# A change to a kernel

A Trainium2 kernel in Tile. Each change is traced through the code before it is run; then its result is given, and at the end why.

## The inputs

From the reference program:

~~~python
D_MODEL = 1024
BATCH = 1
SEQ = 1024
DEPTH = 1
DEC_BATCH = 8
DEC_SEQ = 16
PAST_LEN = 2048
CHUNK = 64
HEAD_DIM = 64
H_A = 8
H_B = 8
W_A = H_A * HEAD_DIM
W_B = H_B * HEAD_DIM
BAND_CHUNKS = 8
BAND_PAST = BAND_CHUNKS * CHUNK
BAND_LEN = BAND_PAST + CHUNK
MAX_REL = 128
Q_BLOCK = 128
PLE_DIM = 256
PEER_HEADS = 8
PEER_DK = 128
N_KEYS = 128
N_EXPERTS = N_KEYS * N_KEYS
PEER_TOPK = 16
PEER_TOKEN_BLOCK = 256
RMS_EPS = 1e-6
FORGET_BIAS_INIT = 3.0
IN_W = 3 * W_A + H_A + 3 * W_B + 2 * D_MODEL
IN_SPLITS = [int(s) for s in np.cumsum([W_A, W_A, W_A, H_A, W_B, W_B, W_B, D_MODEL])]
kernel_name = "fox_chunkband_peer_streaming_encoder"
~~~

The reference program's inputs, by name, type and shape:

~~~text
x_prompt: float32 [1, 1024, 1024]
x_sample: float32 [8, 16, 1024]
cache_a_k: float32 [1, 8, 2048, 8, 64]
cache_a_v: float32 [1, 8, 2048, 8, 64]
cache_a_logf: float32 [1, 8, 2048, 8]
cache_b_k: float32 [1, 8, 512, 8, 64]
cache_b_v: float32 [1, 8, 512, 8, 64]
p_prompt: float32 [1, 1, 1024, 256]
p_sample: float32 [1, 8, 16, 256]
g_mix: float32 [1, 1024]
w_in: float32 [1, 1024, 5128]
b_f: float32 [1, 8]
qn_a: float32 [1, 64]
kn_a: float32 [1, 64]
qn_b: float32 [1, 64]
kn_b: float32 [1, 64]
rel_bias_b: float32 [1, 8, 257]
w_up_a: float32 [1, 512, 1024]
w_up_b: float32 [1, 512, 1024]
w_out: float32 [1, 1024, 1024]
g_ffn: float32 [1, 1024]
peer_wq: float32 [1, 1024, 1024]
peer_subkeys: float32 [1, 8, 2, 128, 64]
peer_u: float32 [1, 16384, 1024]
peer_v: float32 [1, 16384, 1024]
g_ple: float32 [1, 1024]
w_ple_gate: float32 [1, 1024, 1024]
w_ple_proj: float32 [1, 256, 1024]
~~~

## The kernel

This version passes the check below. Parts that the changes do not touch are left out, as marked.

~~~python
from contextlib import ExitStack
from collections import deque
import concourse.bass as bass
import concourse.tile as tile
from concourse import mybir
from concourse.masks import make_identity
F32 = mybir.dt.float32
F32R = mybir.dt.float32r
BF = mybir.dt.bfloat16
I32 = mybir.dt.int32
U32 = mybir.dt.uint32
AF = mybir.ActivationFunctionType
OP = mybir.AluOpType
AX = mybir.AxisListType
PSUM = bass.MemoryType.PSUM
P = 128
D = 1024
NT = 9
# ... lines 19 to 26 left out
SM = 6
PB = (2, 2)
SETUP = -1500
SC = (16, 10, 8)
NH = (6, 5, 5)
RING = 5
GD = 2
# ... lines 34 to 42 stand in the diff
    nc = tc.nc
    top = ExitStack()
    def pool(stack, name, bufs=1, **kw):
        return stack.enter_context(tc.tile_pool(name=name, bufs=bufs, reuse_waits="tile", **kw))
    const = pool(top, "const")
    dram = pool(top, "dram", space=bass.MemoryType.DRAM)
    psb = psz = pss = psv = None
    wide = [0]
    def psum(stack, nb, nz, ns, w, nv=0):
        nonlocal psb, psz, pss, psv
# ... lines 53 to 55 left out
        psv = pool(stack, f"psv{nb}{nz}{w}", nv, space=PSUM) if nv else None
# ... lines 57 to 60 left out
    gat = steps = None
    def bank(name, w=512):
        return psb.tile([P, 512], F32, tag="b1", name=name)
    def zbank(name):
        return psz.tile([P, 512], F32, tag="z", name=name)
    def abank(name, i):
        return (zbank if i % 2 == 0 else bank)(name)
    def evac(out, in_):
        nc.scalar.copy(out, in_)
    ident = const.tile([P, P], F32, name="ident")
    make_identity(nc, ident)
    ident_b = const.tile([P, P], BF, name="ident_b")
    nc.vector.tensor_copy(ident_b, ident)
# ... lines 74 to 86 left out
    def const_loads():
        nc.sync.dma_start(qn, I["qn"])
        nc.vector.tensor_scalar(qn, qn, -0.125, None, op0=OP.mult)
        nc.sync.dma_start(kn, I["kn"].rearrange("(o a) c -> o a c", o=1).broadcast_to([P, 2, P]))
        nc.sync.dma_start(bfv, I["b_f"].rearrange("(o a) -> o a", o=1).broadcast_to([P, 8]))
        nc.sync.dma_start(rb0, I["rb0"].rearrange("(o a) -> o a", o=1).broadcast_to([P, 8]))
# ... lines 93 to 95 left out
    fr = ExitStack()
# ... lines 97 to 161 left out
    def wload(src, nk, w, name, extra=None, eng=None):
# ... lines 163 to 177 left out
    def mm3(out, lh, ll, ws, a=0, b=None, first=True, last=True):
        nk = len(ws)
        for k, (wh, wl) in enumerate(ws):
# ... lines 181 to 188 left out
    def transposed(aT, row, s0, name, scale=None):
# ... lines 190 to 203 left out
    def norm_phase(g, tiles, aT):
        rs = ExitStack()
        row = pool(rs, f"row{g}", 2, **({"side": "right"} if g == 0 else {}))
        xs = []
        for t in tiles:
            xs.append(row.tile([P, D], F32, tag="x", name=f"x{t}", bufs=len(tiles) if g == 0 else 2))
# ... lines 210 to 215 left out
        for n, t in enumerate(tiles):
# ... lines 217 to 221 left out
            nc.vector.scalar_tensor_tensor(sq, x, r, gm, op0=OP.mult, op1=OP.mult)
            transposed(aT, sq, n * P, f"n1{t}")
        rs.close()
    def attention_phase(g, tiles, aT, yT):
        st = ExitStack()
# ... lines 227 to 236 left out
        if dec is not None:
            with tc.high_priority(offset=SETUP):
# ... lines 239 to 242 left out
        def load_unit(u):
            br = u // 4
            ws = wload(I["wu"][u], 8, 384, f"wu{g}{u}", extra=I["wfl"] if u == UNITS[0] else None,
# ... lines 246 to 255 left out
            if br == 1:
                Dn = at.tile([P, 2, 256], F32, tag="Dn", name=f"Dn{g}{u}")
                nc.sync.dma_start(Dn, I["biasP"][u - 4])
                for h in range(2):
                    hh = 2 * (u - 4) + h
                    nc.vector.tensor_scalar(Dn[:, h, :], Dn[:, h, :], rb0[:, hh:hh + 1], -1.0,
                                            op0=OP.subtract, op1=OP.mult)
                    nc.vector.memset(Dn[0:64, h, 192:256], BIG)
            return ws, kT, vU, Dn
        def project(u, n, t, ws, kT, vU, Dn):
# ... lines 266 to 270 left out
            if u == UNITS[0]:
                nc.vector.tensor_tensor(fl[:, n, :], z[:, 384:392], bfv, op=OP.add)
            kq = at.tile([P, 256], F32, tag="kq", name=f"kq{nm}", bufs=3 if TS in tiles else 2)
            ss = small.tile([P, 8], F32, tag="ss", name=f"ssz{nm}")
            for h in range(4):
                nc.scalar.activation(kq[:, 64 * h:64 * h + 64], z[:, 64 * h:64 * h + 64], AF.Square, accum_out=ss[:, h:h + 1])
            r = rstd_of(ss[:, 0:4], 64, 4, f"kq{nm}")
            nc.vector.tensor_tensor(kq.rearrange("p (h c) -> p h c", h=4), z[:, 0:256].rearrange("p (h c) -> p h c", h=4),
# ... lines 279 to 285 stand in the diff
            elif t >= 4:
                rows = slice((t - 4) * P, (t - 3) * P)
                ko, vo, cu = O["kB"], O["vB"], u - 4
            else:
                ko = None
            if ko is not None:
                nc.sync.dma_start(ko[rows, cu * P:(cu + 1) * P], kq[:, 0:P])
                nc.sync.dma_start(vo[rows, cu * P:(cu + 1) * P], vt)
            tp = bank(f"tp{nm}")
            nc.tensor.transpose(tp[:, 0:P], kq[:, 0:P], ident)
            nc.tensor.transpose(tp[:, P:2 * P], kq[:, P:2 * P], ident)
            qp = at.tile([P, 2, P], F32, tag="qp", name=f"qp{nm}", bufs=2 * nts if TS in tiles else nts + 1)
            nc.gpsimd.memset(qp, 0.0)
            if t == TS:
                kTs = at.tile([P, P], F32, tag="kTs", name=f"kTs{nm}")
                nc.scalar.copy(kTs, tp[:, 0:P])
                q4 = qp.rearrange("p a c -> p (a c)").rearrange("p (b h i) -> p b h i", b=8, h=2)
                for h in range(2):
                    s = slice(64 * h, 64 * h + 64)
                    nc.scalar.activation(q4[s, :, h, :], tp[s, P:2 * P].rearrange("p (b i) -> p b i", i=16),
                                         AF.Copy, scale=qn[s, br:br + 1])
                pending.append(decode(u, br, qp, kTs, vU[:, slot[TS], :], n, at, dec, yT))
            else:
                nc.scalar.copy(kT[:, t * P:(t + 1) * P], tp[:, 0:P])
                for h in range(2):
                    s = slice(64 * h, 64 * h + 64)
                    nc.scalar.activation(qp[s, h, :], tp[s, P:2 * P], AF.Copy, scale=qn[s, br:br + 1])
                if g < len(GROUPS) - 1:
                    nc.sync.dma_start(kT_d[u, :, t * P:(t + 1) * P], kT[:, t * P:(t + 1) * P])
                    nc.sync.dma_start(v_d[u, :, t, :], vt)
                pending.append([lambda: prompt(g, u, br, t, n, qp, kT, vU, Dn, at, yT)])
# ... lines 317 to 322 left out
        last = []
        for u in UNITS:
            unit = load_unit(u)
            pending.clear()
            for n, t in enumerate(tiles):
                project(u, n, t, *unit)
                if u != UNITS[0]:
                    for f in last[n]:
                        f()
            last = order(list(pending))
            if u == UNITS[0]:
                logf(g, tiles, fl, at, dec)
        for l in last:
# ... lines 336 to 338 left out
    def logf(g, tiles, fl, at, dec):
# ... lines 340 to 345 left out
        nc.scalar.activation(u_, u_, AF.Exp, scale=-1.0)
# ... lines 347 to 386 left out
        if TS in tiles:
            i = tiles.index(TS)
            nc.sync.dma_start(lf_d, lT[0:8, i, :])
            cs = dec.tile([P, 2176], F32, tag="N", name="cs")
# ... lines 391 to 393 left out
            nc.vector.tensor_tensor_scan(cs[:, 0:2064], ones.broadcast_to([P, 2064]), cs[:, 0:2064], 0.0, op0=OP.mult, op1=OP.add)
            cS = dec.tile([P, 2064], F32R, name="cS", bufs=1)
            nc.scalar.copy(cS, cs[:, 0:2064])
            nc.vector.tensor_tensor(cS[64:128, :], cs[64:128, 0:2064], cS[64:128, :].bitcast(F32), op=OP.subtract)
            logf.cS = cS
    pmax = [0]
    def softmax_rows(N, n, nmin, at, name):
        p = at.tile([P, pmax[0]], F32, tag="p", name=f"p{name}", bufs=PB[pmax[0] > 512])
        sm = small.tile([P, 2], F32, tag="sm", name=f"sm{name}")
        nc.scalar.activation(p[:, 0:n], N, AF.Exp, bias=nmin, scale=-1.0, accum_out=sm[:, 0:1])
# ... lines 404 to 406 left out
    def prompt(g, u, br, t, n, qp, kT, vU, Dn, at, yT):
        nm = f"{g}{u}{t}"
        nk = t + 1 if br == 0 else min(t, 4) + 1
        k0 = t + 1 - nk
        W = nk * P
        po = bank(f"po{nm}")
        both = W <= 512 and wide[0] == 1024
        for h in range(2):
            if h == 0 or not both:
                N2 = sbank(f"N{nm}{h}")
            N = N2[:, 512 * h:512 * h + 512] if both else N2
            for c0 in range(0, W, 512):
                c1 = min(W, c0 + 512)
                last = c1 == W
                rhs = kT[:, k0 * P + c0:k0 * P + c1]
                if br == 0:
                    nc.tensor.matmul(N[:, c0:c1], qp[:, h, :], rhs, start=True, stop=False)
                    nc.tensor.matmul(N[:, c0:c1], sel_p[:, 2 * u + h:2 * u + h + 1].broadcast_to([P, P]), cP[:, c0:c1], start=False, stop=not last)
                    if last:
                        nc.tensor.matmul(N[:, W - P:W], ident_b, m_diag, start=False, stop=True)
                else:
                    corner = nk == 5 and c0 == 0
# ... lines 429 to 432 left out
            if br == 0:
                nc.vector.tensor_reduce(mn[:, 0:1], N[:, 0:W], axis=AX.X, op=OP.min)
                m = mn[:, 0:1]
            else:
                v = min(256, W)
                if W > v:
                    nc.vector.tensor_reduce(mn[:, 0:1], N[:, 0:W - v], axis=AX.X, op=OP.min)
                nc.vector.tensor_tensor_reduce(N[:, W - v:W], N[:, W - v:W], Dn[:, h, 256 - v:256], 1.0,
                                               mn[:, 0:1] if W > v else 3.0e38, OP.add, OP.min, mn[:, 1:2])
# ... lines 442 to 444 left out
            for j0 in range(0, nk, 4):
                j1 = min(nk, j0 + 4)
                ps = bank(f"pt{nm}{h}{j0}")
                for j in range(j0, j1):
                    nc.tensor.transpose(ps[:, (j - j0) * P:(j - j0 + 1) * P], p[:, j * P:(j + 1) * P], ident)
                evac(pT[:, j0:j1, :], ps[:, 0:(j1 - j0) * P].rearrange("p (j c) -> p j c", c=P))
# ... lines 451 to 456 stand in the diff
        L = 2048 if br == 0 else 512
        nj = L // P
        nk = nj + 1
        W = L + P
        q3 = qp.rearrange("p a c -> p (a c)").rearrange("p (b q) -> p b q", b=8)
        state = {}
        def scores(s):
            nm = f"d{u}{s}"
            N = dec.tile([P, 2176], F32, tag="N", name=f"N{nm}")
            mn = small.tile([P, 8], F32, tag="mnd", name=f"mn{nm}", bufs=2)
            kc = []
            for b4 in range(4):
                b = 4 * s + b4
                if br == 0:
                    parts = []
                    for q in range(4):
                        kt = dec.tile([P, 512], F32, tag="kc", name=f"kc{nm}{b4}{q}", bufs=KC)
                        nc.sync.dma_start(kt, I["kA"][b, uu, :, q * 512:(q + 1) * 512])
                        parts.append(kt)
                else:
                    kt = dec.tile([P, 512], F32, tag="kc", name=f"kc{nm}{b4}", bufs=KC)
                    nc.sync.dma_start(kt, I["kB"][b, uu])
                    parts = [kt]
                kc.append(parts)
            if br == 1:
                bs = dec.tile([P, 528], F32, tag="bs", name=f"bs{nm}", bufs=1)
                for b4 in range(4):
                    nc.sync.dma_start(bs[32 * b4:32 * b4 + 32, :], I["biasS"][2 * uu:2 * uu + 2].rearrange("h i c -> (h i) c"))
            nch = L // 512
            for q in range(nch + 1):
# ... lines 487 to 500 left out
                if br == 0:
                    nc.scalar.copy(N[:, q * 512:q * 512 + w], ps)
                    nc.vector.tensor_reduce(mn[:, q:q + 1], ps, axis=AX.X, op=OP.min)
                else:
# ... lines 505 to 507 left out
                    else:
                        nc.vector.tensor_tensor(o.rearrange("p (b j) -> p b j", j=16), ps.rearrange("p (b j) -> p b j", j=16),
                                                bs[:, 512:528].unsqueeze(1).broadcast_to([P, 8, 16]), op=OP.subtract)
                        nc.vector.tensor_reduce(mn[:, 0:1], N[:, 0:W], axis=AX.X, op=OP.min)
# ... lines 512 to 514 left out
            nc.scalar.activation(N[:, 0:W], N[:, 0:W], AF.Exp, bias=mn[:, 6:7] if br == 0 else mn[:, 0:1],
                                 scale=-1.0, accum_out=sm[:, 0:1])
            nc.vector.reciprocal(sm[:, 1:2], sm[:, 0:1])
            state[s] = (N, sm)
        def outputs(s):
# ... lines 520 to 522 left out
            for j0 in range(0, nk, 4):
                j1 = min(nk, j0 + 4)
                ps = bank(f"pt{nm}{j0}")
                for j in range(j0, j1):
                    nc.tensor.transpose(ps[:, (j - j0) * P:(j - j0 + 1) * P], N[:, j * P:(j + 1) * P], ident)
                evac(pT[:, j0:j1, :], ps[:, 0:(j1 - j0) * P].rearrange("p (j c) -> p j c", c=P))
            po = bank(f"po{nm}")
            for j0 in range(0, nk, 4):
                vcs = []
                for b4 in range(4):
                    if j0 == nj:
                        vcs.append(None)
                        continue
                    vc = dec.tile([P, 4, P], F32, tag="kc", name=f"vc{nm}{b4}{j0}", bufs=KC)
                    nc.sync.dma_start(vc, I["vA" if br == 0 else "vB"][4 * s + b4, uu, :, j0:j0 + 4, :])
                    vcs.append(vc)
                for j in range(j0, min(nk, j0 + 4)):
                    for b4 in range(4):
                        rhs = vcs[b4][:, j - j0, :] if j < nj else vU
                        nc.tensor.matmul(po[32 * b4:32 * b4 + 32, 0:P], pT[:, j, 32 * b4:32 * b4 + 32], rhs,
                                         start=j == 0, stop=j == nk - 1)
            ob = dec.tile([P, P], F32, tag="ob", name=f"ob{nm}")
            nc.scalar.mul(ob, po[:, 0:P], sm[:, 1:2])
            yd = bank(f"yd{nm}")
            nc.tensor.transpose(yd[:, 0:P], ob, ident)
            for h in range(2):
                src = yd[64 * h:64 * h + 64, 0:P].rearrange("p (b h i) -> p b h i", b=4, h=2)[:, :, h, :]
                dst = yT[64 * h:64 * h + 64, u, n * P + 64 * s:n * P + 64 * s + 64].rearrange("p (b i) -> p b i", i=16)
                nc.scalar.copy(dst, src)
        return [lambda: scores(0), lambda: scores(1), lambda: outputs(0), lambda: outputs(1)]
    h1_d = [dram.tile([P, D], F32, name=f"h1_d{t}") for t in range(NT)]
    n2_d = [dram.tile([P, D], F32, name=f"n2_d{t}") for t in range(NT)]
    rt_d = [dram.tile([3, P, P], F32, name=f"rt_d{t}") for t in range(NT)]
    DT = list(DENSE)
    TD = len(DT) * P
    NC = TD // 32
    G_d = dram.tile([NC, P, P, 32], F32, name="G_d")
    h2_d = [dram.tile([P, D], F32, name=f"h2_d{t}") for t in range(NT)]
    ge_d = dram.tile([len(PRE), P, TD], F32, name="ge_d")
    def merge_phase(g, tiles, ym, aT, yT):
        st = ExitStack()
        aTh, aTl = aT
        mr = pool(st, f"mr{g}", 1, side="right")
        m1 = ExitStack()
# ... lines 567 to 569 left out
        mrow = [mr.tile([P, D], F32, name=f"mr{g}{n}", bufs=1) for n in range(nts)]
        for cg in range(2):
            cs = slice(cg * 512, cg * 512 + 512)
            for br in range(2):
                ws = wload(I["wg"][cg, :, :, br * 512:br * 512 + 512], 8, 512, f"wg{g}{cg}{br}")
                up = mg.tile([P, 4, 512], F32, tag="up", name=f"up{g}{cg}{br}", bufs=2 if g < 2 else 1)
                nc.sync.dma_start(up, I["wup"][cg, :, 4 * br:4 * br + 4, :])
                for n, t in enumerate(tiles):
                    ns = slice(n * P, n * P + P)
# ... lines 579 to 588 stand in the diff
                        nc.vector.scalar_tensor_tensor(tg, tg, 1.0, pu, op0=OP.add, op1=OP.mult)
                        nc.vector.tensor_tensor(mrow[n][:, cs], mrow[n][:, cs], tg, op=OP.add)
        for n, t in enumerate(tiles):
            transposed(aT, mrow[n], n * P, f"mt{g}{t}", scale=0.5)
        m1.close()
        ym.close()
        wpools(st, f"o{g}", 512, 2, 6)
        mg = pool(st, f"mh{g}", 2)
        gf = mg.tile([P, D], F32, name=f"gf{g}", bufs=1)
        nc.sync.dma_start(gf, I["gv"][1:2, :].broadcast_to([P, D]))
        for cg in range(2):
            cs = slice(cg * 512, cg * 512 + 512)
            ws = wload(I["wout"][cg], 8, 512, f"wo{g}{cg}")
            for n, t in enumerate(tiles):
                ns = slice(n * P, n * P + P)
                xr = mg.tile([P, 512], F32, tag="xr", name=f"xr{g}{cg}{t}", bufs=3)
# ... lines 605 to 611 stand in the diff
            ss = small.tile([P, 8], F32, tag="ss", name=f"ss2{t}")
            nc.scalar.activation(n2, mrow[n], AF.Square, accum_out=ss[:, 0:1])
            r = rstd_of(ss[:, 0:1], D, 1, f"n2{t}")
            nc.vector.scalar_tensor_tensor(n2, mrow[n], r, gf, op0=OP.mult, op1=OP.mult)
            nc.sync.dma_start(n2_d[t], n2)
            transposed(aT, n2, n * P, f"n2t{g}{t}")
        st.close()
    def route_phase(g, tiles, aT, first=None):
        r2s = ExitStack()
        aTh, aTl = aT
        r2 = pool(r2s, f"r2{g}", 1, side="right")
        st = ExitStack()
        wpools(st, f"q{g}", 512, 2, 3)
        rt = pool(st, f"rt{g}", 2)
        if first is not None:
# ... lines 627 to 632 left out
        for p in range(2):
            nc.sync.dma_start(skbd[64 * p:64 * p + 64, :, P * p:P * p + P], I["sk"][p])
# ... lines 635 to 640 left out
        for h in range(8):
            sg = wst.tile([P, 8, P], F32, tag="st", name=f"wq{g}{h}s")
            nc.sync.dma_start(sg, I["wq"][h])
            hi = whl.tile([P, 8, P], F32R, tag="hi", name=f"wq{g}{h}h")
            lo = whl.tile([P, 8, P], F32R, tag="lo", name=f"wq{g}{h}l")
            nc.scalar.copy(hi, sg)
            lo_eng.tensor_tensor(lo, sg, hi.bitcast(F32), op=OP.subtract)
            qT = rt.tile([P, T], F32, tag="qT", name=f"qT{g}{h}")
            for s in range(nsp):
# ... lines 650 to 655 left out
                nc.scalar.copy(qT[:, c], ps[:, 0:Nw])
            for n, t in enumerate(tiles):
                ps = bank(f"sc{g}{h}{t}")
                nc.tensor.matmul(ps[:, 0:256], qT[:, n * P:(n + 1) * P], skbd[:, h, :], start=True, stop=True)
                sc = r2.tile([P, 256], F32, tag="sc", name=f"sc{g}{h}{t}", bufs=SC[g])
                nc.scalar.copy(sc, ps[:, 0:256])
                with tc.high_priority(offset=MID[g]):
# ... lines 663 to 667 left out
        with tc.high_priority(offset=MID[g]):
# ... lines 669 to 677 left out
    def route_tile(rt, iota16, tops, topi, nm, t):
        s4 = tops.rearrange("p (h q) k -> p h q k", q=2)
        cs = rt.tile([P, 8, 80], F32, tag="cs", name=f"cs{nm}")
        s1, s2 = s4[:, :, 0, :], s4[:, :, 1, :]
        nc.vector.tensor_tensor(cs[:, :, 0:64].rearrange("p h (a b) -> p h a b", b=8),
                                s1[:, :, 0:8].unsqueeze(3).broadcast_to([P, 8, 8, 8]),
                                s2[:, :, 0:8].unsqueeze(2).broadcast_to([P, 8, 8, 8]), op=OP.add)
        nc.vector.tensor_tensor(cs[:, :, 64:72], s1[:, :, 0:1].broadcast_to([P, 8, 8]), s2[:, :, 8:16], op=OP.add)
        nc.vector.tensor_tensor(cs[:, :, 72:80], s1[:, :, 8:16], s2[:, :, 0:1].broadcast_to([P, 8, 8]), op=OP.add)
        bv = rt.tile([P, 8, 16], F32, tag="bv", name=f"bv{nm}")
        bp = rt.tile([P, 8, 16], U32, tag="bp", name=f"bp{nm}")
        for h in range(8):
            topk16(bv[:, h, :], bp[:, h, :], cs[:, h, :])
# ... lines 691 to 694 left out
        nc.vector.tensor_reduce(sm, gt, axis=AX.X, op=OP.add)
        nc.vector.reciprocal(sm, sm)
        nc.vector.tensor_tensor(gt, gt, sm.unsqueeze(2).broadcast_to([P, 8, 16]), op=OP.mult)
# ... lines 698 to 706 left out
        nc.vector.tensor_scalar(e8, r, 8.0, 8.0, op0=OP.is_equal, op1=OP.mult)
        nc.vector.tensor_scalar(e9, r, 9.0, None, op0=OP.is_equal)
        ab = rt.tile([P, 2, P], BF, tag="ab", name=f"ab{nm}")
        nc.vector.scalar_tensor_tensor(tt, c, -1.0, e9, op0=OP.add, op1=OP.mult)
        nc.vector.tensor_tensor(r, r, tt, op=OP.add)
        nc.vector.tensor_tensor(ab[:, 0, :], r, e8, op=OP.subtract)
        nc.vector.tensor_tensor(tt, c, e9, op=OP.mult)
        nc.vector.tensor_tensor(tt, c, tt, op=OP.subtract)
        nc.vector.tensor_tensor(ab[:, 1, :], tt, e8, op=OP.add)
# ... lines 716 to 718 left out
        ij = rt.tile([P, 2, P], F32, tag="ij", name=f"ij{nm}", bufs=1)
        for q in range(2):
            for hf in range(2):
# ... lines 722 to 726 left out
                nc.vector.tensor_tensor(o4, o4, i4[:, 4 * hf:4 * hf + 4, q, :].unsqueeze(2).broadcast_to([P, 4, 16, 16]),
                                        op=OP.mult)
                for w in (8, 4, 2):
                    nc.vector.tensor_tensor(oh[:, :, 0:w], oh[:, :, 0:w], oh[:, :, w:2 * w], op=OP.add)
                nc.vector.tensor_tensor(ij[:, q, hs], oh[:, :, 0], oh[:, :, 1], op=OP.add)
        if t in DENSE:
            for k, src in enumerate((ij[:, 0, :], ij[:, 1, :], gt.rearrange("p h k -> p (h k)"))):
                nc.sync.dma_start(rt_d[t][k], src)
# ... lines 735 to 830 stand in the diff
        ga = pool(st, "pga", side="right")
        pl = pool(st, "pl", 2)
        wpools(st, "p", 512, 2, 5)
        TG = len(gtiles) * P
        aTg = (ga.tile([P, 8, TG], F32R, name="aTgh"), ga.tile([P, 8, TG], F32R, name="aTgl"))
        gp = pl.tile([P, D], F32, name="gp", bufs=1)
        nc.sync.dma_start(gp, I["gv"][2:3, :].broadcast_to([P, D]))
        wpp = pl.tile([P, 2, 2, 512], F32, name="wpp", bufs=1)
        nc.sync.dma_start(wpp, I["wpp"].rearrange("c p k n -> p c k n"))
        items = []
        for n, t in enumerate(gtiles):
            items.append((t, n, aTg, None))
        for n, t in enumerate(dtiles):
            items.append((t, n, aTd, yacc[n]))
        for t, n, aT, h2 in items:
            if h2 is None:
                h2 = hp.tile([P, D], F32, tag="s", name=f"h2{t}", bufs=3)
                nc.sync.dma_start(h2, h2_d[t])
            n3 = hp.tile([P, D], F32, tag="s", name=f"n3{t}", bufs=3)
            ss = small.tile([P, 8], F32, tag="ss", name=f"ss3{t}")
            nc.scalar.activation(n3, h2, AF.Square, accum_out=ss[:, 0:1])
            r = rstd_of(ss[:, 0:1], D, 1, f"n3{t}")
            nc.vector.scalar_tensor_tensor(n3, h2, r, gp, op0=OP.mult, op1=OP.mult)
            transposed(aT, n3, n * P, f"n3t{t}")
        for cg in range(2):
            cs = slice(cg * 512, cg * 512 + 512)
            ws = wload(I["wpg"][cg], 8, 512, f"wp{cg}")
            for t, n, aT, h2 in items:
                ns = slice(n * P, n * P + P)
                pT = pl.tile([P, 2, P], F32, tag="pT", name=f"ppT{cg}{t}")
                nc.sync.dma_start(pT, I["pT"][:, :, t * P:(t + 1) * P])
                if h2 is None:
                    hr = pl.tile([P, 512], F32, tag="hr", name=f"hr{cg}{t}")
                    nc.sync.dma_start(hr, h2_d[t][:, cs])
                else:
                    hr = h2[:, cs]
                zp = abank(f"zp{cg}{t}", items.index((t, n, aT, h2)) + cg)
                mm3(zp, aT[0][:, :, ns], aT[1][:, :, ns], ws)
                tg = pl.tile([P, 512], F32, tag="tg", name=f"tgp{cg}{t}")
                nc.scalar.activation(tg, zp, AF.Tanh, scale=0.5)
# ... lines 871 to 873 left out
                nc.vector.scalar_tensor_tensor(tg, tg, 1.0, pp, op0=OP.add, op1=OP.mult)
                nc.vector.scalar_tensor_tensor(hr, tg, 0.5, hr, op0=OP.mult, op1=OP.add)
                nc.sync.dma_start(O["y"][t * P:(t + 1) * P, cs], hr)
        st.close()
    def expand_phase():
        st = ExitStack()
        ex = pool(st, "ex", 2)
        W = 8
# ... lines 882 to 885 left out
        def prepare(t):
            src = ex.tile([P, 3, P], F32, tag="src", name=f"src{t}")
            nc.sync.dma_start(src, rt_d[t].rearrange("k p c -> p k c"))
            ps = bank(f"rT{t}")
            for k in range(3):
                nc.tensor.transpose(ps[:, k * P:(k + 1) * P], src[:, k, :], ident)
            rb = ex.tile([P, 2, P], BF, tag="rb", name=f"rb{t}")
            nc.scalar.copy(rb, ps[:, 0:2 * P].rearrange("p (k c) -> p k c", k=2))
            gT = ex.tile([P, P], F32, tag="gT", name=f"gT{t}")
            nc.scalar.copy(gT, ps[:, 2 * P:3 * P])
            return rb, gT
        ready = prepare(DT[0])
        for n, t in enumerate(DT):
            rb, gT = ready
            for c0 in range(0, P, W):
                if c0 % 32 == 0:
                    stage = ex.tile([P, P, 32], F32, tag="stage", name=f"stage{t}{c0}")
                cw = slice(c0, c0 + W)
                oa = ex.tile([P, P, W], BF, tag="oa", name=f"oa{t}_{c0}")
                ga = ex.tile([P, W, P], F32, tag="ga", name=f"ga{t}_{c0}")
                ob = ex.tile([P, W, P], F32, tag="obb", name=f"obb{t}_{c0}")
                nc.vector.tensor_tensor(oa, iota_i, rb[:, 0, cw].unsqueeze(1).broadcast_to([P, P, W]), op=OP.is_equal)
                nc.vector.tensor_tensor(ob, iota, rb[:, 1, cw].unsqueeze(2).broadcast_to([P, W, P]), op=OP.is_equal)
                if (c0 // W) % GD == 0:
                    nc.vector.tensor_tensor(ga, oa.rearrange("p i c -> p c i"),
                                            gT[:, cw].unsqueeze(2).broadcast_to([P, W, P]), op=OP.mult)
                else:
                    for c in range(W):
                        nc.scalar.mul(ga[:, c, :], oa[:, :, c], gT[:, c0 + c:c0 + c + 1])
                for b0 in range(0, W, 4):
                    pg = (bank if b0 % 8 == 0 else zbank)(f"pg{t}{c0}{b0}")
# ... lines 917 to 928 stand in the diff
    def split(out_h, out_l, src, eng):
        nc.scalar.copy(out_h, src)
        return eng.tensor_tensor(out_l, src, out_h.bitcast(F32), op=OP.subtract)
    def hidden(dn, ge, j, n2h, n2l, eng, pre=False):
        us = dn.tile([P, D], F32, tag="s", name=f"us{j}", bufs=3).rearrange("p (k i) -> p k i", k=8)
        nc.sync.dma_start(us, I["uT"][j])
        uh = dn.tile([P, 8, P], F32R, tag="uh", name=f"uh{j}")
        ul = dn.tile([P, 8, P], F32R, tag="ul", name=f"ul{j}")
        split(uh, ul, us, eng)
# ... lines 938 to 940 left out
        else:
            ps = [abank(f"hd{j}_{sp}", j % 3) for sp in range(nsp)]
# ... lines 943 to 947 left out
        for sp in range(nsp):
            nc.scalar.activation(ge[:, sp * Nw:(sp + 1) * Nw], ps[sp][:, 0:Nw], AF.Gelu_apprx_tanh)
    def hidden_phase(dn, n2h, n2l):
        with tc.high_priority(offset=FILL):
            for q, j in enumerate(PRE):
                ge = dn.tile([P, TD], F32, tag="ge", name=f"gp{j}")
                hidden(dn, ge, j, n2h, n2l, nc.gpsimd, True)
                nc.sync.dma_start(ge_d[q], ge)
    def dense_phase(hp, yacc, n2h, n2l):
        st = ExitStack()
        dn = pool(st, "dn", 2)
        GR = 4
        def weights(j):
# ... lines 961 to 964 left out
            ge = hp.tile([P, TD], F32, tag="ge", name=f"ge{j}")
            if j in PRE:
                nc.sync.dma_start(ge, ge_d[PRE.index(j)])
            else:
                hidden(hp, ge, j, n2h, n2l, nc.vector)
            ge3 = ge.rearrange("p (c t) -> p c t", t=32)
# ... lines 971 to 977 stand in the diff
            nc.sync.dma_start(vs, I["pv"][j * P:(j + 1) * P, :])
# ... lines 979 to 984 stand in the diff
                ns = slice(n * P, n * P + P)
                py = sbank(f"py{jn}{n}")
                for q, (vh, vl, wh, wl) in enumerate(grp):
                    a, z = q == 0, q == len(grp) - 1
                    for hf in range(2):
                        c = slice(512 * hf, 512 * hf + 512)
                        nc.tensor.matmul(py[:, c], wh[:, ns], vh[:, c], start=a, stop=False)
# ... lines 992 to 997 stand in the diff
            for q in range(j, j + GR):
                vs.append(values(q))
                if q + 1 < P:
                    ws.append(weights(q + 1))
            if j == 0:
                for n, t in enumerate(DT):
                    nc.sync.dma_start(yacc[n], h1_d[t])
# ... lines 1005 to 1007 left out
    def drain(g, tiles, aT):
        ym = ExitStack()
        ypp = pool(ym, f"yt{g}")
        yT = ypp.tile([P, 8, len(tiles) * P], F32, name=f"yT{g}")
        attention_phase(g, tiles, aT, yT).close()
        merge_phase(g, tiles, ym, aT, yT)
    def pair(stack, g, n, **kw):
        p = pool(stack, f"aT{g}", **kw)
# ... lines 1016 to 1023 stand in the diff
    psum(p0, 3, 2, 3, 512)
    for g, tiles in enumerate(GROUPS):
# ... lines 1026 to 1032 stand in the diff
            p0.close()
            psum(top, 2, 1, 2, 1024, 1)
        lo_eng = nc.gpsimd if g < 2 else nc.vector
        mine = ExitStack()
        new = pair(mine, g, len(tiles), side="right" if g % 2 else "left")
        if g == 0:
            norm_phase(g, tiles, new)
        else:
            r2s, res = route_phase(g - 1, GROUPS[g - 1], aT, lambda: norm_phase(g, tiles, new))
            r2s.close()
# ... lines 1043 to 1048 stand in the diff
    hp = pool(hs, "hp", 2)
# ... lines 1050 to 1061 stand in the diff
    hs.close()
    held.close()
    fr.close()
    top.close()
INS = {
    "x": (1152, 1024), "gv": (3, 1024), "wu": (8, 128, 8, 384), "wfl": (128, 8, 8), "qn": (128, 2), "kn": (2, 128),
    "b_f": (8,), "rb0": (8,), "biasP": (4, 128, 2, 256), "biasS": (8, 16, 528), "lfA": (64, 2048),
# ... lines 1069 to 1071 left out
    "pu": (16384, 1024), "pv": (16384, 1024), "uT": (128, 128, 8, 128),
}
OUTS = {"y": (1152, 1024), "kA": (1152, 512), "vA": (1152, 512), "lf": (8, 1152), "kB": (640, 512), "vB": (640, 512)}
def layout(i):
# ... lines 1076 to 1080 left out
    for br in range(2):
        o = 0 if br == 0 else 1544
        for u in range(4):
            s = slice(u * 128, u * 128 + 128)
            q, k, v = (w[:, o + 512 * j:o + 512 * j + 512][:, s] for j in range(3))
            units.append(np.concatenate([k, q, v], axis=1).reshape(8, 128, 384).transpose(1, 0, 2))
# ... lines 1087 to 1103 left out
    out = {
        "x": x, "gv": np.stack([a["g_mix"][0], a["g_ffn"][0], a["g_ple"][0]]),
        "wu": np.stack(units), "wfl": w[:, 1536:1544].reshape(8, 128, 8).transpose(1, 0, 2),
        "qn": np.stack([np.tile(a["qn_a"][0], 2), np.tile(a["qn_b"][0], 2)], axis=1),
# ... lines 1108 to 1112 left out
        "wg": np.stack([np.concatenate([cols(w[:, o + 512 * g:o + 512 * g + 512]) for o in (3080, 4104)], axis=2)
                        for g in range(2)]),
        "wup": np.stack([np.concatenate([cols(a[n][0][:, 512 * g:512 * g + 512]) for n in ("w_up_a", "w_up_b")], axis=1)
# ... lines 1116 to 1124 left out
def kernel(**inputs):
# ... lines 1126 to 1130 left out
    arrays, ins, outs = {}, {}, {}
    for k, shape in INS.items():
        arrays[f"in_{k}"] = lay[k]
        ins[k] = nc.dram_tensor(f"in_{k}", shape, F32, kind="ExternalInput").ap()
    for k, shape in OUTS.items():
        outs[k] = nc.dram_tensor(f"out_{k}", shape, F32, kind="ExternalOutput").ap()
# ... lines 1137 to 1150 left out
~~~

## The check

Each version is built for the chip and then run in the instruction-level simulator with its race detector on. The run must end, and the outputs must be finite and agree with the reference within bounds. A version can fail by a data race, a semaphore race, a deadlock, NaN or inf, wrong values, a read of memory that it has not written, or a refusal by the build. The simulator fills memory that was never written with NaN and refuses most reads of bytes that still belong to an earlier tile. Tile gives a tile its slot at its first write; tiles of one tag take their slots in the order in which the code first writes them, while other ready work may be reordered; a deadlock over slots is found when the kernel is built. The race detector takes semaphore waits and drains, with what follows from them, as order. Queue order serves between TensorE's matmuls and transposes, except in the row-tile case below; on another engine it does not order a compute instruction's write after an earlier compute instruction's read, whatever the distance. It also counts as data races, when nothing orders them, two engines on one PSUM bank and 32-partition quadrant, reads included; two matmuls from different row tiles of one tiling mode into one bank and quadrant; and two Pool instructions in which different Q7 cores both read or both write the same 16 partitions, the cores being counted from each operand's start partition. A wait on an engine's compute instruction covers its earlier compute instructions. Most reads of SBUF or PSUM bytes last written under another tensor's name are refused, padding included.

## Change 1, to the kernel above

~~~diff
--- before.py
+++ after.py
@@ -34,9 +34,8 @@
 SR = 2
 UNITS = (4, 0, 1, 5, 2, 6, 3, 7)
 LOW = -1000000
-PACE = ((0, 0, 0), (7, 4, 3), (7, 3, 3))
-PEXP = 2
-LAG = 2
+PACE = (0, 0.45, 0.5)
+LAG = 3
 FILL = -300000
 MID = (-500000, -500000, 0)
 def build(tc, I, O):
@@ -279,7 +278,8 @@
                                     r.unsqueeze(2).broadcast_to([P, 4, 64]), op=OP.mult)
             nc.vector.tensor_tensor(kq[:, 0:P], kq[:, 0:P], kn[:, br, :], op=OP.mult)
             vt = vU[:, slot[t], :]
-            gathers(PACE[g][0], nc.scalar.copy(vt, z[:, 256:384]))
+            nc.scalar.copy(vt, z[:, 256:384])
+            gathers(4.5)
             if br == 0:
                 rows = slice(t * P, (t + 1) * P)
                 ko, vo, cu = O["kA"], O["vA"], u
@@ -451,6 +451,7 @@
             for j in range(nk):
                 nc.tensor.matmul(po[64 * h:64 * h + 64, 0:P], vU[:, k0 + j, 64 * h:64 * h + 64], pT[:, j, :],
                                  start=j == 0, stop=j == nk - 1)
+            gathers(0.6 * nk)
         nc.scalar.copy(yT[:, u, n * P:(n + 1) * P], po[:, 0:P])
     def decode(u, br, qp, kTs, vU, n, at, dec, yT):
         uu = u % 4
@@ -579,10 +580,12 @@
                     zp = zbank(f"zg{g}{cg}{br}{t}")
                     mm3(zp, aTh[:, :, ns], aTl[:, :, ns], ws)
                     tg = mg.tile([P, 512], F32, tag="tg", name=f"tg{g}{cg}{br}{t}", bufs=3)
-                    gathers(PACE[g][1], nc.scalar.activation(tg, zp, AF.Tanh, scale=0.5))
+                    nc.scalar.activation(tg, zp, AF.Tanh, scale=0.5)
+                    gathers(5.5)
                     pu = bank(f"pu{g}{cg}{br}{t}")
                     for k in range(4):
                         nc.tensor.matmul(pu, yT[:, 4 * br + k, ns], up[:, k, :], start=k == 0, stop=k == 3)
+                    gathers(3.5)
                     if br == 0:
                         nc.vector.scalar_tensor_tensor(mrow[n][:, cs], tg, 1.0, pu, op0=OP.add, op1=OP.mult)
                     else:
@@ -605,7 +608,8 @@
                 nc.sync.dma_start(xr, I["x"][t * P:(t + 1) * P, cs])
                 zp = abank(f"zo{g}{cg}{t}", n + cg)
                 mm3(zp, aTh[:, :, ns], aTl[:, :, ns], ws)
-                gathers(PACE[g][2], nc.vector.tensor_tensor(mrow[n][:, cs], zp, xr, op=OP.add))
+                nc.vector.tensor_tensor(mrow[n][:, cs], zp, xr, op=OP.add)
+                gathers(5.5)
         for n, t in enumerate(tiles):
             nc.sync.dma_start(h1_d[t], mrow[n])
             n2 = mg.tile([P, D], F32, tag="n2", name=f"n2{g}{t}", bufs=4)
@@ -735,96 +739,117 @@
             return None
         gi = gat.tile([P, P], I32, tag="gi", name=f"gi{t}", bufs=5)
         gg = gat.tile([P, P], F32, tag="gg", name=f"gg{t}", bufs=5)
-        gf = gat.tile([P, P], F32, tag="gf", name=f"gf{t}", bufs=5)
-        nc.vector.scalar_tensor_tensor(gf, ij[:, 1, :], 128.0, ij[:, 0, :], op0=OP.mult, op1=OP.add)
-        nc.vector.tensor_copy(gi, gf)
+        nc.vector.scalar_tensor_tensor(gi, ij[:, 1, :], 128.0, ij[:, 0, :], op0=OP.mult, op1=OP.add)
         nc.vector.tensor_copy(gg, gt.rearrange("p h k -> p (h k)"))
-        return gi, gg, gf
+        return gi, gg
+    route = {}
+    held_by = {}
+    def pin(ins):
+        return tc.keep_in_program_order(ins)
     def gathered(name, src, ap):
         r = gat.tile([P, D], F32, tag="ring", name=name, bufs=RING)
-        nc.gpsimd.indirect_dma_start(out=r, out_offset=None, in_=I[src],
-                                     in_offset=bass.IndirectOffsetOnAxis(ap=ap, axis=0))
+        pin(nc.gpsimd.indirect_dma_start(out=r, out_offset=None, in_=I[src],
+                                         in_offset=bass.IndirectOffsetOnAxis(ap=ap, axis=0)))
         return r
-    route = {}
-    wpad = []
-    def wide_weights():
-        wpad.append(gat.tile([P, 32, 32], F32, name="wpad", bufs=1))
-        nc.gpsimd.memset(wpad[0], 0.0)
-    def u_steps(t):
-        gi, gg, gf = route[t]
-        n2 = gat.tile([P, D], F32, tag="gn2", name=f"gn2{t}", bufs=1)
-        nc.sync.dma_start(n2, n2_d[t])
-        hid = gat.tile([P, P], F32, tag="hid", name=f"hid{t}", bufs=1)
-        for k in range(P):
-            r = gathered(f"u{t}_{k}", "pu", gi[:, k:k + 1])
-            def use(r=r, k=k):
-                with tc.high_priority(offset=LOW):
-                    nc.vector.scalar_tensor_tensor(r, r, 1.0, n2, op0=OP.mult, op1=OP.mult, accum_out=hid[:, k:k + 1])
-                if k == P - 1:
-                    nc.scalar.activation(hid, hid, AF.Gelu_apprx_tanh)
-                    nc.vector.tensor_tensor(hid, hid, gg, op=OP.mult)
-                    ps = bank(f"wT{t}")
-                    nc.tensor.transpose(ps[:, 0:P], hid, ident)
-                    w = gat.tile([P, P], F32, tag="wT", name=f"wTs{t}", bufs=2)
-                    nc.scalar.copy(w, ps[:, 0:P])
-                    route[t] = route[t] + (w,)
-            yield use
-    def v_steps(t):
+    def u_step(t, k):
+        gi, gg = route[t]
+        if k == 0:
+            n2 = gat.tile([P, D], F32, tag="gn2", name=f"gn2{t}", bufs=1)
+            nc.sync.dma_start(n2, n2_d[t])
+            held_by["u", t] = n2, gat.tile([P, P], F32, tag="hid", name=f"hid{t}", bufs=2)
+        n2, hid = held_by["u", t]
+        r = gathered(f"u{t}_{k}", "pu", gi[:, k:k + 1])
+        return lambda: pin(nc.vector.scalar_tensor_tensor(r, r, 1.0, n2, op0=OP.mult, op1=OP.mult,
+                                                          accum_out=hid[:, k:k + 1]))
+    def weights_of(t):
+        hid = held_by["u", t][1]
+        pin(nc.scalar.activation(hid, hid, AF.Gelu_apprx_tanh))
+        pin(nc.vector.tensor_tensor(hid, hid, route[t][1], op=OP.mult))
+    def indices_of(t):
+        gf = gat.tile([P, P], F32, tag="gf", name=f"gf{t}", bufs=1)
+        pin(nc.vector.tensor_copy(gf, route[t][0]))
         ps = bank(f"gT{t}")
-        nc.tensor.transpose(ps[:, 0:P], route[t][2], ident)
-        ix = gat.tile([P, P], I32, tag="ix", name=f"ix{t}", bufs=2)
-        nc.scalar.copy(ix, ps[:, 0:P])
-        for k in range(P):
-            r = gathered(f"v{t}_{k}", "pv", ix[:, k:k + 1])
-            def use(r=r, k=k):
-                c, m = divmod(k, 32)
-                wp = wpad[0]
-                if m == 0:
-                    nc.scalar.copy(wp.rearrange("p a b -> p (a b)")[:, 0:1024:33], route[t][3][:, 32 * c:32 * c + 32])
-                    v_steps.acc = psv.tile([P, 512], F32, tag="acc", name=f"acc{t}{c}")
-                    v_steps.h = gat.tile([P, 256], F32, tag="hq", name=f"hq{t}{c}", bufs=2)
-                    nc.sync.dma_start(v_steps.h, h1_d[t][32 * c:32 * c + 32, :].rearrange("m (q d) -> q m d", q=4))
-                acc, h = v_steps.acc, v_steps.h
-                for q in range(4):
-                    nc.tensor.matmul(acc[32 * q:32 * q + 32, 0:256], wp[:, m, :], r[:, 256 * q:256 * q + 256],
-                                     start=m == 0, stop=m == 31)
-                if m == 31:
-                    nc.vector.tensor_tensor(h, h, acc[:, 0:256], op=OP.add)
-                    nc.sync.dma_start(h2_d[t][32 * c:32 * c + 32, :].rearrange("m (q d) -> q m d", q=4), h)
-            yield use
-    def in_turn(*parts):
-        live = list(parts)
-        while live:
-            for p in list(live):
-                x = next(p, None)
-                if x is None:
-                    live.remove(p)
-                else:
-                    yield x
-    def all_steps():
-        wide_weights()
+        pin(nc.tensor.transpose(ps[:, 0:P], gf, ident))
+        held_by["x", t] = gat.tile([P, P], I32, tag="ix", name=f"ix{t}", bufs=2)
+        pin(nc.scalar.copy(held_by["x", t], ps[:, 0:P]))
+    def turned_of(t):
+        ps = bank(f"wT{t}")
+        pin(nc.tensor.transpose(ps[:, 0:P], held_by["u", t][1], ident))
+        held_by["w", t] = gat.tile([P, P], F32, tag="wT", name=f"wTs{t}", bufs=1)
+        pin(nc.scalar.copy(held_by["w", t], ps[:, 0:P]))
+    def v_step(t, k):
+        if k == 0:
+            held_by["y", t] = gat.tile([P, D], F32, tag="gya", name=f"gya{t}", bufs=1)
+            nc.sync.dma_start(held_by["y", t], h1_d[t])
+        ya, hid = held_by["y", t], held_by["u", t][1]
+        r = gathered(f"v{t}_{k}", "pv", route[t][0][:, k:k + 1])
+        def use():
+            pin(nc.vector.scalar_tensor_tensor(ya, r, hid[:, k:k + 1], ya, op0=OP.mult, op1=OP.add))
+            if k == P - 1:
+                nc.sync.dma_start(h2_d[t], ya)
+        return use
+    def t_step(t, k):
+        r = gathered(f"t{t}_{k}", "pv", held_by["x", t][:, k:k + 1])
+        c, m = divmod(k, 32)
+        def use():
+            if "p" not in held_by:
+                held_by["p"] = gat.tile([P, 32, 32], F32, name="wpad", bufs=1)
+                nc.gpsimd.memset(held_by["p"], 0.0)
+            wp = held_by["p"]
+            if m == 0:
+                pin(nc.scalar.copy(wp.rearrange("p a b -> p (a b)")[:, 0:1024:33],
+                                   held_by["w", t][:, 32 * c:32 * c + 32]))
+                h = gat.tile([P, 256], F32, tag="hq", name=f"hq{t}{c}", bufs=2)
+                nc.sync.dma_start(h, h1_d[t][32 * c:32 * c + 32, :].rearrange("m (q d) -> q m d", q=4))
+                held_by["a"] = psv.tile([P, 512], F32, tag="acc", name=f"acc{t}{c}"), h
+            acc, h = held_by["a"]
+            for q in range(4):
+                pin(nc.tensor.matmul(acc[32 * q:32 * q + 32, 0:256], wp[:, m, :], r[:, 256 * q:256 * q + 256],
+                                     start=m == 0, stop=m == 31))
+            if m == 31:
+                nc.vector.tensor_tensor(h, h, acc[:, 0:256], op=OP.add)
+                nc.sync.dma_start(h2_d[t][32 * c:32 * c + 32, :].rearrange("m (q d) -> q m d", q=4), h)
+        return use
+    def plan():
+        def run(f, t, a=0, b=P):
+            return [(f, t, k) for k in range(a, b)]
+        def mixed(x, y):
+            out = []
+            n = max(len(x), len(y))
+            for i in range(0, n, 2):
+                for z in (x, y):
+                    out += z[i * len(z) // n // 2 * 2:(i + 2) * len(z) // n // 2 * 2] if i + 2 < n else z[i * len(z) // n // 2 * 2:]
+            return out
         a, b, c, d, e = GT
-        yield from u_steps(a)
-        yield from in_turn(v_steps(a), u_steps(b))
-        yield from u_steps(c)
-        yield from v_steps(b)
-        yield from in_turn(v_steps(c), u_steps(d))
-        yield from in_turn(v_steps(d), u_steps(e))
-        yield from v_steps(e)
+        head = lambda f, t, xs: xs[:8] + [(f, t)] + xs[8:]
+        ahead = lambda t, xs: xs[:10] + [(weights_of, t)] + xs[10:18] + [(indices_of, t), (turned_of, t)] + xs[18:]
+        s = run(u_step, a)
+        s += ahead(a, run(u_step, b, 0, 64)) + mixed(run(t_step, a), run(u_step, b, 64))
+        s += ahead(b, run(u_step, c, 0, 72)) + run(t_step, b)
+        s += run(u_step, c, 72)
+        s += head(weights_of, c, run(u_step, d, 0, 32)) + mixed(run(v_step, c), run(u_step, d, 32))
+        s += head(weights_of, d, run(u_step, e, 0, 32)) + mixed(run(v_step, d, 0, 104), run(u_step, e, 32))
+        s += ahead(e, run(v_step, d, 104)) + run(t_step, e)
+        return iter(s)
     waiting = deque()
-    def gathers(n, after=None):
-        gathers.n += n
-        with ExitStack() as e:
-            if after is not None:
-                e.enter_context(tc.issue_after(after.ins))
-            for _ in range(n):
-                use = next(steps, None)
-                if use is not None:
-                    waiting.append(use)
-                if waiting and (use is None or len(waiting) > LAG):
-                    waiting.popleft()()
-                if not waiting:
-                    break
+    def next_gather():
+        x = next(steps, None)
+        while x is not None and len(x) == 2:
+            x[0](x[1])
+            x = next(steps, None)
+        if x is not None:
+            gathers.n += 1
+            waiting.append(x[0](*x[1:]))
+        if waiting and (x is None or len(waiting) > LAG):
+            waiting.popleft()()
+    def gathers(us):
+        gathers.due += us * gathers.rate
+        while gathers.due >= 2 and steps is not None:
+            gathers.due -= 2
+            next_gather()
+            next_gather()
+    gathers.due = gathers.rate = 0
+    steps = None
     gathers.n = 0
     def ple_phase(hp, gtiles, dtiles, yacc, aTd):
         st = ExitStack()
@@ -917,12 +942,12 @@
                     for c in range(4):
                         nc.tensor.matmul(pg[:, c * P:(c + 1) * P], ga[:, b0 + c, :], ob[:, b0 + c, :], start=True, stop=True)
                     o = (c0 + b0) % 32
-                    last = nc.scalar.copy(stage[:, :, o:o + 4].rearrange("p j t -> p t j"), pg.rearrange("p (t j) -> p t j", t=4))
+                    nc.scalar.copy(stage[:, :, o:o + 4].rearrange("p j t -> p t j"), pg.rearrange("p (t j) -> p t j", t=4))
                 if c0 == 64 and n + 1 < len(DT):
                     ready = prepare(DT[n + 1])
                 if c0 % 32 == 32 - W:
                     nc.sync.dma_start(G_d[4 * n + c0 // 32], stage)
-                gathers(PEXP, last)
+                gathers(2)
         st.close()
     nsp = -(-TD // 512)
     Nw = TD // nsp
@@ -971,7 +996,8 @@
             nc.vector.tensor_tensor(ge3, ge3, gj, op=OP.mult)
             wh = dn.tile([P, TD], F32R, tag="wh", name=f"wh{j}", bufs=5)
             wl = dn.tile([P, TD], F32R, tag="wl", name=f"wl{j}", bufs=5)
-            gathers((j + 1) * left[0] // P - j * left[0] // P, split(wh, wl, ge, nc.vector))
+            split(wh, wl, ge, nc.vector)
+            gathers(0.35)
             return wh, wl
         def values(j):
             vs = dn.tile([P, D], F32, tag="s", name=f"vs{j}", bufs=SR)
@@ -979,6 +1005,7 @@
             vh = dn.tile([P, D], F32R, tag="vh", name=f"vh{j}", bufs=4)
             vl = dn.tile([P, D], F32R, tag="vl", name=f"vl{j}", bufs=4)
             split(vh, vl, vs, nc.vector)
+            gathers(0.25)
             return vh, vl
         def down(grp, jn):
             for n in range(len(DT)):
@@ -992,6 +1019,7 @@
                         nc.tensor.matmul(py[:, c], wh[:, ns], vl[:, c], start=False, stop=False)
                         nc.tensor.matmul(py[:, c], wl[:, ns], vh[:, c], start=False, stop=z)
                 nc.vector.tensor_tensor(yacc[n], yacc[n], py, op=OP.add)
+                gathers(0.4)
         ws = [weights(0)]
         for j in range(0, P, GR):
             vs = []
@@ -1016,8 +1044,6 @@
         return tuple(p.tile([P, 8, n * P], F32R, name=f"aT{q}{g}") for q in "hl")
     GT = [t for g in GROUPS for t in g if t not in DENSE]
     gs = ExitStack()
-    steps = iter(())
-    left = [0]
     held = ExitStack()
     aT = None
     p0 = ExitStack()
@@ -1026,7 +1052,7 @@
         last = g == len(GROUPS) - 1
         if g == 1:
             gat = pool(gs, "gat", side="right")
-            steps = all_steps()
+            steps = plan()
             p0.close()
             psum(p0, 3, 2, 2, 512, 1)
         if last:
@@ -1043,6 +1069,7 @@
             held.close()
             route.update(res)
         held, aT = mine, new
+        gathers.rate = PACE[g]
         drain(g, tiles, aT)
     de = ExitStack()
     hs = ExitStack()
@@ -1050,12 +1077,14 @@
     r2s, res = route_phase(2, GROUPS[2], aT)
     hidden_phase(hp, *aT)
     r2s.close()
+    gathers.rate = 1
     expand_phase()
     dp = pool(de, "dp")
     yacc = [dp.tile([P, D], F32, name=f"yacc{t}") for t in DT]
-    left[0] = 2 * P * len(GT) - gathers.n
+    gathers.rate = (2 * P * len(GT) - gathers.n) / P
     dense_phase(hp, yacc, *aT)
-    gathers(9999)
+    while waiting:
+        next_gather()
     gs.close()
     ple_phase(hp, GT, DT, yacc, aT)
     de.close()
~~~

### Trace

1. The hunks in order.
 - Constants: `PACE` becomes one rate per group, `LAG` goes from 2 to 3, and `PEXP` goes.
 - project, prompt, merge (tanh, pu, out), expand, weights, values, down: `gathers(us)` now adds time to a budget instead of `issue_after` a given instruction.
 - route_tile: `gi` (I32) is written directly, and the per-tile `gf` goes.
 - Gather block: `u_step`, `v_step` (vector accumulation into `gya`), `t_step` (matmul into `acc`), `plan`, `next_gather`, `pin`. Tags touched are ring, gn2, hid, gf, ix, wT, gya, hq, wpad, acc, b1.
 - Tail: `steps = plan()`, the rates, and the closing `while waiting`.

2. Index write. `scalar_tensor_tensor(gi, ij[:,1,:], 128.0, ij[:,0,:])` gives 128*j+i, at most 16383. The Trainium skill's VectorE page says compute is fp32 and integers are exact below 2^24, so an integer-valued result lands exactly in I32. `gi` is written before `route[t]` is used. `indices_of` copies it back into F32 `gf`, transposes that and writes I32 `ix`; values stay exact.

3. Does the plan cover everything once? The u runs are a 128, b 64+64, c 72+56, d 32+96, e 32+96, or 640. The second halves are t a 128, t b 128, v c 128, v d 104+24, t e 128, or 640. In `mixed(run(t_step,a), run(u_step,b,64))`, n=128. For y of length 64: i=0 gives [0:0], since 2*64//128=1 rounds to 0; i=2 gives [0:2]; i=126 gives [62:]. Slices are contiguous, so nothing is lost or repeated. The total 1280 equals `2 * P * len(GT)` for five tiles.

4. Does a use run before its weights? `next_gather` appends one gather and pops when more than 3 wait. `weights_of(a)` comes after ten gathers of b, by which time u a 127 has been popped. `weights_of(c)` and `weights_of(d)` come after eight gathers. For e, the list v d 104..127 has 24 entries: weights after 10, index and transpose after 18, then 6 more, then t e. `held_by["x",e]` thus exists at t e 0, and `hid` d is weighted before v d 0. Closed by the positions.

5. Ring: RING=5, LAG=3. When gather k is emitted, uses through k-4 have been emitted. Slot reuse needs use k-5. A middle trip, k=70, needs use 65, and 66 is already in. The last trips drain through `while waiting`. If the list is unfinished there, `waiting` stays at 3 while steps remain, so the loop also finishes the list before emptying.

6. gn2 has bufs=1, and `nc.sync.dma_start(n2, n2_d[t])` for b is emitted at u b 0, before uses a 125..127 are emitted. Is that a cycle? The load waits for use a 127. Those uses need their own ring rows and gn2 a, not gn2 b. Gather b 0 needs only its ring slot. The load is not pinned, so it may be delayed while pinned work goes on; use b 0 comes after a 127 in the pinned order. No circle.

7. hid has bufs=2. hid c reuses a's slot; a's last reader is `turned_of(a)`, well before u c 0. hid d reuses b's slot; `turned_of(b)` occurs at entry 18 of u c. hid e reuses c's slot, whose last reader is v c 127; its use is emitted within the first gathers of e. The first write of hid e is the use of u e 0, which stands behind v c 127 in the deque. wT with bufs=1: `turned_of(b)` follows all of t a; e follows all of t b. gya with bufs=1: v d 0 comes 32 gathers of e after v c ends, so the store of gya c has already been emitted.

8. Banks. `indices_of` takes `gT`, copies it out, then `turned_of` takes `wT`. The heaviest caller is prompt: `po` is live after h=0 when `gathers(0.6 * nk)` runs. With `psum(top, 2, 1, 2, 1024, 1)` read as two b1 slots, po and gT make two, and wT follows after gT's copy. In merge, `pu` is live at `gathers(3.5)`: again two at most. In down, `py` has been added into yacc before the call; in expand, pg has been copied. Fits.

9. acc has one psv slot. Only one t list runs at a time; m=31 adds acc into h, then m=0 of the next c claims it. The four matmuls write partitions 32q..32q+31, one column tile each, with all 128 rows, so no two row tiles meet in a bank. `start=m == 0` clears a bank × quadrant, as the Trainium skill's PSUM page says, and the q groups lie in different quadrants. `wpad` is zeroed at the first use, then its diagonal (stride 33) is rewritten per c; off-diagonal zeros persist. Each read word has a writer.

10. Can the plan outrun routing? `hidden_phase(hp, *aT)` with `DT` points to the last group being DENSE, so GT is groups 0 and 1. In g=1 only group 0 is routed. Budget per tile is 36 + 36 + 11 = 83 plus prompt, about 4.8*(t+1+min(t,4)+1), below 50 in this group. Three tiles give at most roughly 400*0.45=180 gathers, while u c starts at entry 128+64+192=384. The group sizes are in left-out lines. A two-tile group 0 thus leaves ample margin, and in g=2 all five are routed by `route.update(res)` before the rate is set. At 180 or fewer the t list of a (from 192) has not begun when `p0.close()` runs for the last group.

11. Closing pace. Dense calls: 128*0.35 + 128*0.25 + 32*4*0.4 = 44.8+32+51.2 = 128, and rate is the remainder over 128. The remainder ends within a pair or so and `while waiting` completes it. `gs.close()` comes after, and `ple_phase` reads `h2_d[t]` written by each v or t list.

12. v arithmetic: `scalar_tensor_tensor(ya, r, hid[:, k], ya)` starts from h1 and adds hid*row per token, with `gi[:, k]` giving token-major rows. That matches h1 plus the expert sum. Both tensor inputs start at partition 0, so the quadrant hazard on the VectorE page does not arise. In-place `ya` is element for element, and the chain across k goes through tracked tiles.

13. Space per partition: gf 2560 to 512, hid +512, wT -512, gya +4096: net +2048 bytes. The total cannot be formed from the printed lines. `pin` depends on `tc.keep_in_program_order`, whose body is not printed; every pinned instruction depends only on earlier ones, so program order is feasible under it. The removed `issue_after` only set pace, not data order.

14. Weighing: no printed line gives a certain fault. The riskiest new access is the gn2 reload emitted ahead of the last three uses of the previous tile; it is closed because the load is unpinned and those uses need nothing of it. Remaining doubt lies in the 2 KiB growth and the pinning call. The forecast is a pass.

Verdict before the run: it passes the check (chance of passing: 70 in 100).

### Result

The version passed the check. It also gave the right result on a Trainium2 chip.

## Why change 1 passed

A near version read memory that it had not written, or went out of bounds:

~~~text
RuntimeError: Attempt to read data for sbuf tensor hid3_27554 (id: 4144) accessed memory that's potentially conflicting with
  - hid1_16361 (line 759, 
~~~

From that version to this one:

~~~diff
--- before.py
+++ after.py
@@ -829,6 +829,6 @@
         s += run(u_step, c, 72)
         s += head(weights_of, c, run(u_step, d, 0, 32)) + mixed(run(v_step, c), run(u_step, d, 32))
-        s += head(weights_of, d, run(u_step, e, 0, 32)) + mixed(run(v_step, d), run(u_step, e, 32))
-        s += [(weights_of, e), (indices_of, e), (turned_of, e)] + run(t_step, e)
+        s += head(weights_of, d, run(u_step, e, 0, 32)) + mixed(run(v_step, d, 0, 104), run(u_step, e, 32))
+        s += ahead(e, run(v_step, d, 104)) + run(t_step, e)
         return iter(s)
     waiting = deque()
~~~

The place that could break most easily is `weights_of(t)`, which reads all 128 columns of `hid` at once. The columns are written by the delayed `use` closures: while the plan lasts, `next_gather` pops one only when `len(waiting) > LAG`, so after the first gathers three uses always trail. Plan entries of length 2 run immediately and do not wait for the deque. The rule, from the code: at least three later gathers must follow `u_step(t, 127)` before `weights_of(t)`.

The passing plan gives ten for a, b and e through `ahead`, and eight for c and d through `head`. For e those ten come from `run(v_step, d, 104)`, held back from `mixed`.

The near version had `mixed(run(v_step, d), run(u_step, e, 32))`, whose last slices are v d 126, 127 and then u e 126, 127. When `(weights_of, e)` ran next, the uses of v d 127, u e 126 and u e 127 were still waiting. The Gelu therefore read two columns of e's `hid` that had no writer yet. With `bufs=2` that slot last held c's tile, so the read met its bytes: "hid3_27554 ... potentially conflicting with hid1_16361". That e is tile 3 and c tile 1 is likely, since `GROUPS` is not printed. Before the change, the Gelu stood inside the last `use`, under `if k == P - 1`, so it could not come early.

The trace in hindsight. Step 4 decided it: it counted the gathers between the last u step and `weights_of`, including 24 entries for e with the weights after 10. The near run bears that count out. Step 14 named the gn2 reload as the riskiest access, while the near run points at `weights_of` against the deque, which step 4 had already closed. Steps 8, 10 and 13 leaned on left-out lines: the body of `psum`, the group sizes, and the pinning call with the space total. The pass settles that the build found room and no slot deadlock; the chip's right result comes from its own run.

To carry over. When writes are deferred through a lag queue and a whole-tile read is placed in the same plan, count the entries between the last producer and that read for every tile, the final one included, and compare with the lag.
